# A change to a kernel

A Trainium2 kernel in raw Bass. Each change is traced through the code before it is run; then its result is given, and at the end why.

## The inputs

From the reference program:

~~~python
D_MODEL = 1024
BATCH = 1
SEQ = 512
DEPTH = 2
GRID_W = 64
CTX_LEN = 256
N_MIXERS = 3
DN_ALPHA = (2 * DEPTH) ** 0.25
DN_BETA = (8 * DEPTH) ** -0.25
LN_EPS = 1e-5
RK_HEAD = 64
RK_HEADS = D_MODEL // RK_HEAD
RK_DECAY_LORA = 64
RK_ICLR_LORA = 64
RK_GATE_LORA = 128
RK_DECAY_SCALE = math.exp(-0.5)
RK_GN_EPS = 64e-5
POOL_WINDOWS = (2, 4, 8, 16)
POOL_GROUP = D_MODEL // len(POOL_WINDOWS)
GDN_HEAD = 128
GDN_HEADS = D_MODEL // GDN_HEAD
GDN_CONV = 4
GDN_CHUNK = 64
GDN_NORM_EPS = 1e-6
GDN_IN = 4 * D_MODEL + 4 * GDN_HEADS
D_FF = 2816
N_EXPERTS = 8
TOP_K = 2
D_FF_EXPERT = 1408
N_RWKV_LAYERS = len(range(0, DEPTH, N_MIXERS))
N_POOL_LAYERS = len(range(1, DEPTH, N_MIXERS))
N_GDN_LAYERS = len(range(2, DEPTH, N_MIXERS))
N_DENSE_LAYERS = len(range(0, DEPTH, 2))
N_MOE_LAYERS = len(range(1, DEPTH, 2))
DEPTH_2 = 1
HEAD_DIM = 64
MIX_WIDTH = D_MODEL
WIDTH_A = MIX_WIDTH // 2
WIDTH_B = MIX_WIDTH - WIDTH_A
N_HEADS_A = WIDTH_A // HEAD_DIM
CONV_WIDTH = 3
def setup_inputs(seed=0):
    out = dict(first_inputs(seed))
    for name, value in second_inputs(seed + 1).items():
        if name != "x":
            out[name + "_2"] = value
    return out
def setup_inputs(seed=0):
    import zlib
    import numpy as np
    out = dict(_drawn_inputs(seed))
    spreads = {}
    factors = {'ctx': 5.675,
     'c_ctx': 5.844,
     'rk_w1': 3.408,
     'rk_w2': 3.507,
     'rk_k_k': 6.218,
     'rk_lnx_g': 3.09,
     'rk_lnx_b': 8.0,
     'moe_router_b': 5.662,
     'norm1_g_2': 3.198,
     'q_norm_a_2': 8.0,
     'k_norm_a_2': 8.0,
     'q_norm_b_2': 8.0,
     'k_norm_b_2': 8.0,
     'lambda_q1_2': 3.799,
     'lambda_k1_2': 3.555,
     'lambda_q2_2': 4.277,
     'lambda_k2_2': 3.64,
     'conv_b_2': 5.056}
    for name, (base, spread) in spreads.items():
        noise = np.random.default_rng([zlib.crc32(name.encode()), seed]).standard_normal(out[name].shape)
        drawn = base * np.exp(spread * noise) if base else spread * noise
        out[name] = jnp.asarray(drawn.astype(out[name].dtype))
    for name, factor in factors.items():
        out[name] = (out[name] * factor).astype(out[name].dtype)
    return out
~~~

## The kernel

This version passes the check below. Parts that the changes do not touch are left out, as marked.

~~~python
from contextlib import ExitStack
import numpy as np
from concourse import mybir
from concourse.bass import AP, IndirectOffsetOnAxis, ds
F32 = mybir.dt.float32
I32 = mybir.dt.int32
F32R = mybir.dt.float32r
ALU = mybir.AluOpType
ACT = mybir.ActivationFunctionType
AX = mybir.AxisListType.X
P = 128
D = 1024
KT = D // P
SEQ = 512
# ... lines 15 to 17 left out
BANK = 512
FF = 2816
FT = FF // P
NE = 8
FE = 1408
ET = FE // P
TT = SEQ // P
# ... lines 25 to 33 left out
GRID_W = 64
CH = 64
# ... lines 36 to 40 left out
PADW = 8
LEVELS = (1, 2, 4, 8, 16, 32)
COLS = {}
# ... lines 44 to 50 left out
CONST = {}
# ... lines 52 to 59 left out
    def __init__(self, sem, names, first=0):
        self.sem, self.names, self.next, self.first = sem, list(names), 0, first
        assert len(set(self.names)) == len(self.names)
    def at(self, name, it=0):
        return it * len(self.names) + self.names.index(name) + (1 + self.first)
# ... lines 65 to 68 left out
    def did(self, name):
        assert self.names[self.next % len(self.names)] == name, (name, self.names[self.next % len(self.names)])
        self.next += 1
        return self.sem, 1
class Ring:
    def __init__(self, nc, ctx):
        with nc.sbuf_tensor("w_ring_parts", [P, SLOTS * SLOT], F32R) as self.parts:
# ... lines 76 to 90 left out
    def end(self, n, drains_per_chunk=1):
# ... lines 92 to 95 left out
class Split:
    def __init__(self, nc, ctx, ring, name, width):
        self.nc, self.ring, self.width = nc, ring, width
        hi, lo = (ctx.enter_context(nc.sbuf_tensor(f"sb_{q}_{name}", [P, SLOTS, width], F32R)) for q in ("hi", "lo"))
        self.hi, self.lo = ([t[:, s, :] for s in range(SLOTS)] for t in (hi, lo))
    def leading(self, act, s, trip):
        act.wait_ge(self.ring.loaded[s], (self.ring.fills[s] + trip + 1) * 16)
        self.nc.scalar.activation(self.hi[s], self.ring.buf[s][:, 0:self.width], ACT.Copy).then_inc(
            self.ring.rounded[s], 1)
# ... lines 105 to 108 left out
    def project(self, pe, ps, n, m_tiles, k_tiles, hi, lo, entered):
        ring = self.ring
        def body(s, trip, c):
            pe.wait_ge(ring.split[s], ring.splits[s] + trip + 1)
            pe.wait_ge(ring.drained[s], ring.drained_at(s, trip - 1))
            for m in range(m_tiles):
                out = ps[:, 2 * s + m, :]
                for k in range(k_tiles):
                    at = (k * m_tiles + m) * P
                    w_hi = self.hi[s][:, at:at + P]
                    w_lo = self.lo[s][:, at:at + P]
# ... lines 120 to 127 left out
    def end(self, n):
# ... lines 129 to 131 left out
class Stream:
    EARLY, HALF = 9, FT // 2
    def __init__(self, kernel, ctx, name, up=FT):
        self.nc, self.ring, self.name, self.UP = kernel.nc, kernel.ring, name, up
        self.hi, self.lo = ([ctx.enter_context(self.nc.sbuf_tensor(f"sb_{q}_{name}{i}", [P, 2 * KT * P], F32R)) for i in range(2)]
                            for q in ("hi", "lo"))
        self.w_hi, self.w_lo, self.half, self.x_hi, self.x_lo = (
            kernel.sem(f"{name}_{q}") for q in ("weights_leading", "weights_rest", "half_used", "hidden_leading", "hidden_rest"))
# ... lines 140 to 145 left out
    def leading(self, act, item):
        n, at, width = self.where(item)
        before = item - 2
        if 0 <= before:
            if before >= self.UP and (before - self.UP) % 2 == 0:
                act.wait_ge(self.half, (before - self.UP) // 2 + 1)
            else:
                self.chunk_used(act, self.where(before)[0])
        act.wait_ge(self.ring.loaded[n % SLOTS], (self.ring.fills[n % SLOTS] + n // SLOTS + 1) * 16)
        self.nc.scalar.activation(self.hi[item % 2][:, 0:width], self.ring.buf[n % SLOTS][:, at:at + width], ACT.Copy).then_inc(
            self.w_hi, 1)
    def rest(self, dve, item):
        n, at, width = self.where(item)
        dve.wait_ge(self.w_hi, item + 1)
        self.nc.vector.tensor_tensor(self.lo[item % 2][:, 0:width], self.ring.buf[n % SLOTS][:, at:at + width],
                                     self.hi[item % 2][:, 0:width].bitcast(F32), ALU.subtract).then_inc(self.w_lo, 1)
    def up(self, pe, ps, n, hi, lo, entered=None):
# ... lines 163 to 177 stand in the diff
        s = n % SLOTS
        out = ps[:, 2 * s, :]
        pe.wait_ge(ring.drained[s], ring.drained_at(s, n // SLOTS - 1))
        for b in range(2):
            item = self.UP + 2 * c + b
            w_hi, w_lo = self.hi[item % 2], self.lo[item % 2]
            pe.wait_ge(self.w_lo, item + 1)
# ... lines 185 to 196 left out
    def hidden_rest(self, dve, k, x, lo, hi):
        dve.wait_ge(self.x_hi, k + 1)
        self.nc.vector.tensor_tensor(lo, x, hi.bitcast(F32), ALU.subtract).then_inc(self.x_lo, 1)
class Entry:
    def __init__(self, kernel, ctx, name, src, own, gamma, beta, layer, scale, shift, SQ, R, H, HH=None, HL=None):
        self.k, self.nc, self.src, self.own, self.SQ, self.R, self.H, self.HH, self.HL = kernel, kernel.nc, src, own, SQ, R, H, HH, HL
        self.gamma, self.beta, self.center = gamma, beta, beta is not None
        self.by, self.plus = (kernel.mod[:, layer, at:at + KT, 0] for at in (scale, shift))
# ... lines 205 to 211 stand in the diff
        self.dve_m = kernel.marks(name + "_dve", (["s01", "s23", "s03"] + [f"c{k}" for k in range(KT)] if center else
                                                  ["q7", "q6", "s67", "q5", "s57"]) + ["by"] + ["scaled"] * center + ["plus", "rec"]
                                  + [x for k in range(KT + 2) for x in [f"n{k}"] * (k < KT) + [f"h{k - 2}"] * (k >= 2 and k % 2 == 0)]
                                   * (HH is not None))
    def pool(self):
        if self.center:
            self.nc.gpsimd.tensor_tensor(self.SQ[:, 2, :], self.src[:, 4, :], self.src[:, 5, :], ALU.add).then_inc(
                *self.pool_m.did("s45"))
    def tensor(self, pe, idle=None):
        ps, src, SQ, mean = self.k.ps, self.src, self.SQ, self.k.con("mean")
        if self.center:
            for x, part in enumerate((src[:, 6, :], src[:, 7, :], SQ[:, 2, :], SQ[:, 0, :])):
                if x == 2:
                    pe.wait_ge(self.pool_m.sem, self.pool_m.at("s45"))
                if x == 3:
                    pe.wait_ge(self.dve_m.sem, self.dve_m.at("s03"))
                last = pe.matmul(ps[:, 6, :], mean, part, start=(x == 0), stop=(x == 3))
# ... lines 229 to 240 stand in the diff
            if self.center:
                act.wait_ge(dve_m.sem, dve_m.at(f"c{k}"))
# ... lines 243 to 252 stand in the diff
            act.wait_ge(dve_m.sem, dve_m.at(f"n{k}"))
            S.activation(self.HH[:, k, :], self.own[:, k, :], ACT.Identity, bias=self.cols[:, 1, k:k + 1],
                         scale=self.cols[:, 0, k:k + 1]).then_inc(self.k.s_hi, 1)
# ... lines 256 to 261 stand in the diff
                             scale=self.gamma[:, k:k + 1]).then_inc(*act_m.did(f"x{k}"))
    def vector_sums(self, dve, weights):
        V, SQ, R, src, own, dve_m, act_m, ps = (self.nc.vector, self.SQ, self.R, self.src, self.own, self.dve_m, self.act_m, self.k.ps)
        if self.center:
            for a, b in ((0, 1), (2, 3)):
                V.tensor_tensor(SQ[:, a // 2, :], src[:, a, :], src[:, b, :], ALU.add).then_inc(*dve_m.did(f"s{a}{b}"))
            dve.wait_ge(dve_m.sem, dve_m.at("s23"))
            V.tensor_tensor(SQ[:, 0, :], SQ[:, 0, :], SQ[:, 1, :], ALU.add).then_inc(*dve_m.did("s03"))
            dve.wait_ge(self.pe_m.sem, self.pe_m.at("mean"))
            for k in range(KT):
                V.tensor_tensor(src[:, k, :], src[:, k, :], ps[:, 6, :], ALU.subtract).then_inc(*dve_m.did(f"c{k}"))
        else:
            for k, total in ((7, None), (6, "s67"), (5, "s57")):
                V.tensor_tensor(SQ[:, k, :], src[:, k, :], src[:, k, :], ALU.mult).then_inc(*dve_m.did(f"q{k}"))
                if total:
                    dve.wait_ge(dve_m.sem, dve_m.at(f"q{k}"))
                    V.tensor_tensor(SQ[:, 7, :], SQ[:, 7, :], SQ[:, k, :], ALU.add).then_inc(*dve_m.did(total))
        V.tensor_tensor(self.cols[:, 0, :], self.gamma, self.by, ALU.mult).then_inc(*dve_m.did("by"))
        if self.center:
            V.tensor_tensor(self.cols[:, 1, :], self.beta, self.by, ALU.mult).then_inc(*dve_m.did("scaled"))
            dve.wait_ge(dve_m.sem, dve_m.at("scaled"))
# ... lines 283 to 294 stand in the diff
                dve.wait_ge(act_m.sem, act_m.at(f"h{k}"))
            else:
                dve.wait_ge(self.k.s_hi, self.k.parted + k + 1)
                V.tensor_scalar(self.H[:, k, :], own[:, k, :], self.cols[:, 0, k:k + 1], self.cols[:, 1, k:k + 1], ALU.mult,
                                ALU.add).then_inc(*dve_m.did(f"h{k}"))
                dve.wait_ge(dve_m.sem, dve_m.at(f"h{k}"))
# ... lines 301 to 307 stand in the diff
    def __init__(self, kernel, src, gamma, beta, layer, scale, shift, SQ, R):
        self.k, self.nc, self.src, self.gamma, self.beta, self.SQ, self.R = kernel, kernel.nc, src, gamma, beta, SQ, R
# ... lines 310 to 316 stand in the diff
    def pool(self):
        self.nc.gpsimd.tensor_tensor(self.SQ[:, 2, :], self.src[:, 4, :], self.src[:, 5, :], ALU.add).then_inc(
            *self.pool_m.did("s45"))
    def tensor(self, pe, idle):
        ps, src, SQ, mean = self.k.ps, self.src, self.SQ, self.k.con("mean")
        for x, part in enumerate((src[:, 6, :], src[:, 7, :], SQ[:, 2, :], SQ[:, 0, :])):
            if x == 2:
                pe.wait_ge(self.pool_m.sem, self.pool_m.at("s45"))
            if x == 3:
                pe.wait_ge(self.dve_m.sem, self.dve_m.at("s03"))
            last = pe.matmul(ps[:, 6, :], mean, part, start=(x == 0), stop=(x == 3))
# ... lines 328 to 336 stand in the diff
            act.wait_ge(dve_m.sem, dve_m.at(f"c{k}"))
# ... lines 338 to 344 stand in the diff
                         scale=self.gamma[:, k:k + 1]).then_inc(*act_m.did(f"x{k}"))
    def vector(self, dve, weights):
        V, src, SQ, R, ps, dve_m, act_m = self.nc.vector, self.src, self.SQ, self.R, self.k.ps, self.dve_m, self.act_m
        for a, b in ((0, 1), (2, 3)):
            V.tensor_tensor(SQ[:, a // 2, :], src[:, a, :], src[:, b, :], ALU.add).then_inc(*dve_m.did(f"s{a}{b}"))
        dve.wait_ge(dve_m.sem, dve_m.at("s23"))
        V.tensor_tensor(SQ[:, 0, :], SQ[:, 0, :], SQ[:, 1, :], ALU.add).then_inc(*dve_m.did("s03"))
        dve.wait_ge(self.pe_m.sem, self.pe_m.at("mean"))
        for k in range(KT):
# ... lines 354 to 363 stand in the diff
            V.tensor_scalar(self.k.H[:, k, :], self.k.X[:, k, :], mod[:, self.layer, self.scale + k, 0:1],
                            mod[:, self.layer, self.shift + k, 0:1], ALU.mult, ALU.add).then_inc(*dve_m.did(f"h{k}"))
# ... lines 366 to 376 left out
def load_chunks(sp, ring, src, n, width):
    def body(s, trip, c):
        sp.wait_ge(ring.used[s], ring.used_at(s, trip - 1))
        sp.dma_start(ring.buf[s][:, 0:width], src[ds(c, 1), :, :].rearrange("a p n -> (a p) n")).then_inc(
            ring.loaded[s], 16)
    over_chunks(sp, n, body)
def project(pe, ring, ps, n, m_tiles, k_tiles, moving, width=BANK, between=None):
# ... lines 384 to 393 left out
class Kernel:
# ... lines 395 to 398 left out
    def sb(self, ctx, name, *shape):
        return ctx.enter_context(self.nc.sbuf_tensor("sb_" + name, [P, *shape], F32))
    def right(self, ctx, name):
        return ctx.enter_context(self.nc.sbuf_tensor("sb_" + name, [P, KT, SEQ], F32, side="right"))
    def before(self, name, *shape):
        with self.nc.sbuf_tensor(f"sb_{name}", [P, *shape], F32) as early:
            pass
        return early
    def shared(self, ctx, name, *shape):
        with self.nc.sbuf_tensor(f"sb_{name}", [P, *shape], F32) as whole:
            pass
        return whole, ctx.enter_context(self.nc.sbuf_tensor(f"sb_{name}_rest", [P, *shape], F32R))
    def marks(self, name, names, first=0):
        return Marks(self.sem(name), names, first)
    def sem(self, name):
        sem = self.nc.alloc_semaphore(name=name)
# ... lines 415 to 421 left out
        a = COLS[name][0] + i
        return self.par[:, a:a + n]
# ... lines 424 to 432 stand in the diff
            ctx = self.ctx
            self.ring = Ring(nc, ctx)
            self.par = self.sb(ctx, "params", NCOL)
            self.cst = self.sb(ctx, "consts", KEPT)
            self.mod = self.sb(ctx, "mod", 3, 48, 2)
            self.tiny = self.sb(ctx, "tiny", 8)
            self.cs = self.sb(ctx, "c_silu", 3, KT, 2)
            self.ps = ctx.enter_context(nc.psum_tensor("ps", [P, 8, BANK], F32))
# ... lines 441 to 444 left out
            self.s_hi, self.s_lo, self.parted = self.sem("parts_leading"), self.sem("parts_rest"), 0
# ... lines 446 to 460 left out
    def rwkv(self):
        YG = xr = self.B0
        with ExitStack() as mix:
# ... lines 464 to 467 left out
            with ExitStack() as parts:
                XKL, XVL, XVH = (parts.enter_context(self.nc.sbuf_tensor(f"sb_{n}", [P, KT, TOK], F32R)) for n in ("xk_lo", "xv_lo", "xv_hi"))
# ... lines 470 to 475 left out
    def opening(self, h, xx, xk, xv, xr, TW, TA, TG, s_wr, KV1, s_kst, XKL, XVL, XVH):
        nc, A, ring, ps, mod = self.nc, self.A, self.ring, self.ps, self.mod
        S, V, G = nc.scalar, nc.vector, nc.gpsimd
        NR, NADA = KT // 2, 8
        R = SEQ // GRID_W
# ... lines 481 to 485 left out
        dve_m = self.marks("mix_dve", [f"{q}{k}" for q in ("xw", "xa", "xk") for k in range(KT)] + ["xg"]
                           + [f"xv{k}" for k in range(KT)] + ["xr"])
        pe_m = self.marks("mix_pe", [f"{q}{k}" for q in ("w", "a") for k in range(KT)] + ["g"])
        act_m = self.marks("mix_act", ["w", "a", "g"])
# ... lines 490 to 494 left out
        CHUNK = 2 * KT * P
        raw = [ring.all[:, 2 * b * CHUNK:(2 * b + 1) * CHUNK] for b in range(2)]
        w_lo = [ring.parts[:, 2 * b * CHUNK:(2 * b + 1) * CHUNK] for b in range(2)]
        w_hi = [ring.parts[:, (2 * b + 1) * CHUNK:(2 * b + 2) * CHUNK] for b in range(2)]
        with ExitStack() as st:
            KV0, row = self.sb(st, "kv0", 2, TOK), self.sb(st, "ada_row", 4, BANK)
            KV = (KV0, KV1)
            XKH = st.enter_context(nc.sbuf_tensor("sb_xk_hi", [P, KT, TOK], F32R))
            XH, XL, whole = (XKH, XVH), (XKL, XVL), (xk, xv)
            lw = [b[:, :, :].rearrange("p a n -> p (a n)")[:, 0:KT * P] for b in (KV0, KV1, row)]
            first = [ring.buf[s][:, 0:2048] for s in range(3)]
# ... lines 506 to 620 left out
                    def weights(c):
                        act.wait_ge(s_in[c], 32)
                        if c >= 2:
                            act.wait_ge(s_kd, c - 1)
                            act.wait_ge(s_vd, c - 1)
                        S.activation(w_hi[c % 2], raw[c % 2], ACT.Copy).then_inc(s_wh, 1)
# ... lines 627 to 716 left out
                    def weights(c):
                        dve.wait_ge(s_wh, c + 1)
                        V.tensor_tensor(w_lo[c % 2], raw[c % 2], w_hi[c % 2].bitcast(F32), ALU.subtract).then_inc(s_wl, 1)
# ... lines 720 to 778 left out
    def pairs(self, TW, TA, TG, YG, xr, s_wr, s_kst):
        nc, A, ring, ps = self.nc, self.A, self.ring, self.ps
        V, S, G = nc.vector, nc.scalar, nc.gpsimd
# ... lines 782 to 898 left out
        with ExitStack() as st:
# ... lines 900 to 931 left out
            with nc.Block() as block:
# ... lines 933 to 1104 left out
                                pe.wait_ge(o_act.sem, o_act.at("root", p - 2))
# ... lines 1106 to 1110 left out
                            pe.wait_ge(o_act.sem, o_act.at("root", p - 2))
# ... lines 1112 to 1120 left out
                                    pe.wait_ge(f_act.sem, f_act.at("root", p + 2))
# ... lines 1122 to 1159 left out
                        def at(d):
                            return slice(chunk_at(n, d), chunk_at(n, d) + CH)
# ... lines 1162 to 1167 left out
                                pe.wait_ge(f_pool.sem, f_pool.at("R", p))
# ... lines 1169 to 1329 left out
                            act.wait_ge(o_pe.sem, o_pe.at("var", p))
# ... lines 1331 to 1383 left out
                def _(dve):
# ... lines 1385 to 1394 left out
                                    dve.wait_ge(f_pool.sem, f_pool.at("R", p - 1))
# ... lines 1396 to 1400 left out
                            dve.wait_ge(f_act.sem, f_act.at("root", p))
# ... lines 1402 to 1410 left out
                    def output(x, p):
                        if x == "yc":
                            dve.wait_ge(o_pe.sem, o_pe.at("mean", p))
                            return V.tensor_tensor(YS[:, 1, :], YS[:, 0, :], ps[:, 6, :], ALU.subtract)
                        lo, hi = OUT_CUTS[int(x[3])]
                        dve.wait_ge(o_act.sem, o_act.at("root", p))
# ... lines 1417 to 1419 left out
                    for kind, p, x in plan:
# ... lines 1421 to 1456 left out
                        elif head == "Z":
                            dve.wait_ge(pe_c.sem, pe_c.at(x, p))
                            end = PE2[:, u, 0, chunk_at(n, 0) // CH:chunk_at(n, 0) // CH + 1]
# ... lines 1460 to 1468 left out
    def residual(self, name, src, n, m_tiles, k_tiles, moving, layer, gate, alpha, load_x=None, parts=False):
        with ExitStack() as st:
            split = None
            if parts:
                split = Split(self.nc, st, self.ring, name, m_tiles * k_tiles * P)
                split.whole = [moving(k) for k in range(k_tiles)]
                split.x_hi, split.x_lo = (st.enter_context(self.nc.sbuf_tensor(f"sb_{name}_{q}", [P, k_tiles, SEQ], F32R))
# ... lines 1476 to 1482 left out
    def residual_block(self, name, src, n, m_tiles, k_tiles, moving, layer, gate, alpha, load_x, split):
        nc, ring, ps, X = self.nc, self.ring, self.ps, self.X
        T = X if alpha is None else self.T
        V = nc.vector
        width = m_tiles * k_tiles * P
        s_a = self.sem(name + "_scaled") if alpha is not None else None
        s_x = self.sem(name + "_x_in") if load_x is not None else None
        with nc.Block() as block:
# ... lines 1491 to 1527 left out
            def _(dve):
                if split:
                    for k in range(k_tiles):
                        dve.wait_ge(self.s_hi, self.parted + k + 1)
                        V.tensor_tensor(split.x_lo[:, k, :], split.whole[k], split.x_hi[:, k, :].bitcast(F32),
                                        ALU.subtract).then_inc(self.s_lo, 1)
# ... lines 1534 to 1548 left out
    def norm(self, name, src, gamma, beta, layer, scale, shift):
        with ExitStack() as st:
            SQ, R = self.sb(st, name + "sq", KT, SEQ), self.sb(st, name + "r", SEQ)
            whole = Norm(self, src, gamma, beta, layer, scale, shift, SQ, R)
            with self.nc.Block() as block:
                @block.gpsimd
                def _(pool):
# ... lines 1556 to 1562 stand in the diff
                @block.vector
                def _(dve):
                    whole.vector(dve, lambda: None)
    def rwkv_out(self):
        self.residual("wo", self.A["w_o"], 4, 2, KT, lambda k: self.B0[:, k, :], 0, 16, ALPHA, load_x=self.A["xT"], parts=True)
    def ffn(self):
        nc, A, ring, ps, H, X, mod = self.nc, self.A, self.ring, self.ps, self.H, self.X, self.mod
        S, V = nc.scalar, nc.vector
# ... lines 1571 to 1577 left out
        with ExitStack() as st:
# ... lines 1579 to 1613 left out
            FEAT = st.enter_context(nc.sbuf_tensor("sb_ffn_features", [P, 2 * KT, SEQ], F32R))
            HH, HL = FEAT[:, 0:KT, :], FEAT[:, KT:2 * KT, :]
            NORM = self.before("ffn_squares", KT + 1, SEQ)
            EARLY = st.enter_context(nc.sbuf_tensor("sb_ffn_early", [P, flow.EARLY, SEQ], F32R))
            enter = Entry(self, st, "ln00", self.T, self.T, self.col("lng", 0, 8), self.col("lnb", 0, 8), 0, 32, 24,
# ... lines 1619 to 1623 left out
            def whole(k):
                return HID[:, k, :]
            with nc.Block() as block:
                @block.sync
                def _(sp):
                    for s, trip, c in steps(FT + KT):
# ... lines 1630 to 1634 left out
                        if c == 6:
                            sp.wait_ge(self.s_lo, self.parted + KT)
# ... lines 1637 to 1649 left out
                def _(pe):
                    enter.tensor(pe)
                    for c in range(FT):
                        flow.up(pe, ps, c, lambda k: HH[:, k, :], lambda k: HL[:, k, :], (self.s_lo, self.parted))
# ... lines 1654 to 1656 left out
                        flow.down(pe, ps, c, hidden_hi, hidden_lo)
                        if c:
                            ada_sum(pe, UP + c - 1)
# ... lines 1660 to 1668 stand in the diff
                            act.wait_ge(enter.act_m.sem, enter.act_m.at(f"x{KT - 1}"))
                            S.activation(X[:, :, :], X[:, :, :], ACT.Copy, scale=ALPHA).then_inc(s_scaled, 1)
                        flow.chunk_used(act, c)
                        act.wait_ge(ring.drained[s], ring.drained_at(s, trip - 1))
                        S.activation(G[:, s, :], ps[:, 2 * s, :], ACT.Silu).then_inc(silu_m[s], 1)
                    for k in range(flow.EARLY, FT):
                        if k == flow.HALF:
                            flow.leading(act, FT + 1)
                        flow.hidden_leading(act, k, whole(k), hidden_hi(k))
                    for item in range(FT + 2, FT + 2 * KT):
                        flow.leading(act, item)
# ... lines 1680 to 1688 stand in the diff
                            flow.hidden_rest(dve, c - 2, whole(c - 2), hidden_lo(c - 2), hidden_hi(c - 2))
                        dve.wait_ge(silu_m[s], trip + 1)
                        V.tensor_tensor(whole(c), G[:, s, :], ps[:, 2 * s + 1, :], ALU.mult).then_inc(ring.drained[s], 1)
# ... lines 1692 to 1718 left out
    def pool(self):
        nc, ring, ps, X, T = self.nc, self.ring, self.ps, self.X, self.T
        V, S = nc.vector, nc.scalar
        R, WIDE = SEQ // GRID_W, GRID_W + 2 * PADW
# ... lines 1723 to 1726 left out
        dve_m = self.marks("pool_dve", [f"n{k}" for k in order] + [x for g in groups for x in
                                                                  [f"s{g}.{i}" for i in range(g + 1)] + [f"mean{g}", f"pooled{g}"]] + ["gps"])
        act_m = self.marks("pool_act", [f"h{k}" for k in order] + [f"x{k}" for k in order])
        Q = self.B0
        with ExitStack() as st:
# ... lines 1732 to 1734 left out
            NORM = self.sb(st, "pool_squares", KT + 1, SEQ)
            enter = Entry(self, st, "ln01", X, X, self.col("lng", 8, 8), self.col("lnb", 8, 8), 1, 8, 0,
# ... lines 1737 to 1739 left out
            with nc.Block() as block:
# ... lines 1741 to 1749 left out
                def _(act):
                    enter.scalar_sums(act, lambda: None)
                    for k in order:
                        act.wait_ge(dve_m.sem, dve_m.at(f"n{k}"))
                        S.activation(pad[:, k, :, inside], grid(X[:, k, :]), ACT.Identity, bias=enter.cols[:, 1, k:k + 1],
                                     scale=enter.cols[:, 0, k:k + 1]).then_inc(*act_m.did(f"h{k}"))
                    for k in order:
                        S.activation(X[:, k, :], X[:, k, :], ACT.Identity, bias=enter.beta[:, k:k + 1],
                                     scale=enter.gamma[:, k:k + 1]).then_inc(*act_m.did(f"x{k}"))
                    for k in order:
                        act.wait_ge(act_m.sem, act_m.at(f"x{k}"))
# ... lines 1761 to 1767 stand in the diff
                        pe.wait_ge(dve_m.sem, dve_m.at(f"pooled{g}"))
                        for m in range(2):
                            for k in range(2):
# ... lines 1771 to 1774 left out
                @block.vector
                def _(dve):
                    def mine(name):
# ... lines 1778 to 1784 stand in the diff
                        a = pad[:, 2 * g:2 * g + 2, :, :]
                        for i, (lo, back, ahead) in enumerate(((1, 1, 0), (2, 1, 1), (4, 2, 2), (8, 4, 4))[0:g + 1]):
                            b = sums[i % 2]
                            hi = WIDE - ahead - (0, 1, 2, 4)[i]
# ... lines 1789 to 1800 left out
                        last.then_inc(*dve_m.did(f"mean{g}"))
# ... lines 1802 to 1824 left out
    def experts(self):
        nc, A, ring, ps, H = self.nc, self.A, self.ring, self.ps, self.H
# ... lines 1827 to 1835 left out
        V, S = nc.vector, nc.scalar
# ... lines 1837 to 1849 left out
        pe_m = trip_marks("moe_pe", [f"up{c}" for c in range(5)] + ["t0", "up5", "up6", "t1", "up7", "t2", "x0", "x1"]
                          + [f"down{j}" for j in range(DOWN)])
        act_m = trip_marks("moe_act", [f"silu{c}" for c in range(5)] + ["t0", "silu5", "silu6", "t1", "silu7", "t2", "x0", "x1"]
                           + [f"y{j}" for j in range(DOWN)])
        dve_m = trip_marks("moe_dve", [f"hid{c}" for c in range(5)] + ["t0", "hid5", "hid6", "t1", "hid7", "t2", "x0", "x1"])
# ... lines 1855 to 1857 left out
        with ExitStack() as st:
            def parted(name, *shape):
                return (st.enter_context(nc.sbuf_tensor(f"sb_{name}_{q}", [P, *shape], F32R)) for q in ("hi", "lo"))
# ... lines 1861 to 1864 left out
            with nc.sbuf_tensor("sb_moe_w_first", [P, SLOT], F32):
                SQ = self.before("moe_squares", KT + 1, SEQ)
            WH, WL = parted("moe_w", SLOTS, SLOT)
            whole = Norm(self, self.T, self.col("lng", 16, 8), self.col("lnb", 16, 8), 1, 32, 24, SQ[:, 0:KT, :], SQ[:, KT, :])
            raw = [*ring.buf, *(t[:, :, :].rearrange("p k n -> p (k n)")[:, 0:SLOT] for t in (self.B0, self.H, self.T))]
            L = self.sb(st, "logit", TT, NE)
# ... lines 1871 to 1873 left out
            rank, E, Z, mx, first, second, sel, row, tmp, tmp2, tmp3, tmp4, jump = (
# ... lines 1875 to 1879 left out
            cnt, nt, start, end, base = (self.sb(st, n, NE) for n in ("rcntx", "rnt", "rstart", "rend", "rbase"))
# ... lines 1881 to 1889 left out
            with nc.Block() as block:
# ... lines 1891 to 1932 left out
                def _(pe):
# ... lines 1934 to 1938 left out
                    def turn_hidden(b, i):
                        pe.wait_ge(dve_m.sem, dve_m.at(f"hid{min(UP - 1, ((4 * b + 4) * P - 1) // HCOL)}", i))
                        for k in range(4 * b, min(4 * b + 4, ET)):
                            last = pe.transpose(ps[:, HTB[b], (k % 4) * P:(k % 4 + 1) * P], HR[:, k * P:(k + 1) * P],
                                                self.con("id"))
                        last.then_inc(*pe_m.did(f"t{b}"))
                    def three(out, x_hi, x_lo, w_hi, w_lo, first, end):
                        pe.matmul(out, x_lo, w_hi, start=first, stop=False)
                        pe.matmul(out, x_hi, w_lo, start=False, stop=False)
                        return pe.matmul(out, x_hi, w_hi, start=False, stop=end)
# ... lines 1949 to 1955 stand in the diff
                    last.then_inc(s_l, 1)
                    for t in range(TT):
# ... lines 1958 to 2030 left out
                def _(act):
                    def leading(c, i):
                        s, at = slot_at(c, i)
                        r, n = raw_at(c, i)
                        act.wait_ge(loaded[r], (n + 1) * 16)
                        S.activation(WH[:, s, :], raw[r], ACT.Copy).then_inc(rounded[s], 1)
                    def ahead(c, i):
                        act.wait_ge(pe_m.sem, pe_m.at(mark_of[c - 1], i) if c else pe_m.at(mark_of[ROUND - 1], i - 1))
                        leading((c + 2) % ROUND, i + (c + 2) // ROUND)
# ... lines 2040 to 2121 left out
                    V.tensor_scalar(first[:, :, :], rank[:, :, :], 0.5, None, ALU.is_lt).then_inc(*did("first"))
# ... lines 2123 to 2148 left out
                    V.tensor_tensor(end[:, :], start[:, :], nt[:, :], ALU.add).then_inc(*did("end"))
# ... lines 2150 to 2247 left out
    def collect(self):
        nc, A, ps, T, X = self.nc, self.A, self.ps, self.T, self.X
        V, S = nc.vector, nc.scalar
# ... lines 2251 to 2253 left out
        dve_m = self.marks("collect_dve", [f"{q}{t}" for t in range(TT) for q in ("a", "b")])
# ... lines 2255 to 2293 left out
    def attention(self):
        nc, A, ring, ps, X, T, H, mod = self.nc, self.A, self.ring, self.ps, self.X, self.T, self.H, self.mod
        V, S = nc.vector, nc.scalar
        with ExitStack() as st:
            NORM = self.before("qkv_squares", KT + 1, SEQ)
# ... lines 2299 to 2309 left out
    def qkv(self, QK, VV, lam, NORM, s_g):
        nc, A, ring, ps, H = self.nc, self.A, self.ring, self.ps, self.H
        V, S = nc.vector, nc.scalar
# ... lines 2313 to 2320 left out
        with nc.sbuf_tensor("sb_qkv_hh", [P, KT, SEQ], F32R, side="right") as HH:
            with nc.sbuf_tensor("sb_qkv_hl", [P, KT, SEQ], F32R, side="right") as HL:
                pass
        self.T, self.B0 = self.right(self.t, "t_more"), self.right(self.b, "b0_more")
        with ExitStack() as st:
            SQ, R = H, self.sb(st, "qk_r", SEQ)
# ... lines 2327 to 2329 left out
            enter = Entry(self, st, "rms1", self.X, H, self.col("n1g", 0, 8), None, 2, 8, 0, NORM[:, 0:KT, :], NORM[:, KT, :], H, HH, HL)
            with nc.Block() as block:
# ... lines 2332 to 2352 left out
                def _(pe):
                    def three(out, x_hi, x_lo, w_hi, w_lo, first, end):
                        pe.matmul(out, x_hi, w_lo, start=first, stop=False)
                        pe.matmul(out, x_lo, w_hi, start=False, stop=False)
                        return pe.matmul(out, x_hi, w_hi, start=False, stop=end)
# ... lines 2358 to 2366 left out
                    def squares(lo, hi):
# ... lines 2368 to 2371 left out
                    def spreads(lo):
                        for i in range(lo, lo + 4):
# ... lines 2374 to 2376 left out
                            pe.matmul(ps[:, i % 4, :], spread[j:j + 32, i, :], R[j:j + 32, :], start=True, stop=True).then_inc(s_sp, 1)
                    enter.tensor(pe)
                    for c in range(NQ):
# ... lines 2380 to 2392 stand in the diff
                            for b in range(2):
                                last = pe.matmul(ps[0:12, 6 + b, :], tab[0:33, :], oh[0:33, b * BANK:(b + 1) * BANK],
                                                 start=True, stop=True)
                            last.then_inc(s_b[1], 1)
                        if c == 4:
                            pe.wait_ge(lam_d.sem, lam_d.at("prod"))
                            pe.wait_ge(s_b[2], 2)
                            pe.matmul(ps[:, 6, 0:2], self.con("ones"), lam[:, 0:2], start=True, stop=True).then_inc(lam_p, 1)
                    pe.wait_ge(flow.w_lo, NQ + 1)
# ... lines 2402 to 2408 left out
                    pe.wait_ge(flow.w_lo, NQ + 2)
# ... lines 2410 to 2412 left out
                    pe.wait_ge(flow.w_lo, NQ + 3)
# ... lines 2414 to 2480 left out
    def heads(self, QK, VV, lam, O, s_g):
        nc, ps = self.nc, self.ps
        V, S, G = nc.vector, nc.scalar, nc.gpsimd
# ... lines 2484 to 2486 left out
        OUT, OUTB, WIDE = 6, 7, 5
# ... lines 2488 to 2516 left out
        pe_m, act_m, dve_m = self.marks("at_pe", pe_names), self.marks("at_act", act_names), self.marks("at_dve", dve_names)
        pool_m = self.marks("at_pool", [f"q{t}.{kind}" for t in range(TT) for kind in (1, 0)])
        s_gain = self.sem("gain_scaled")
        with ExitStack() as st:
# ... lines 2521 to 2529 left out
            gain, mean, scale = self.sb(st, "out_gain", 1), self.sb(st, "out_mean", 2, TT), self.sb(st, "out_scale", TT, TT)
# ... lines 2531 to 2724 left out
    def convffn(self):
        nc, A, ring, ps, X, H, mod = self.nc, self.A, self.ring, self.ps, self.X, self.H, self.mod
        V, S = nc.vector, nc.scalar
# ... lines 2728 to 2732 left out
        with ExitStack() as st:
# ... lines 2734 to 2738 left out
            NORM = self.before("conv_squares", KT + 1, SEQ)
# ... lines 2740 to 2841 left out
def _blocks(w, width, dtype=np.float32):
# ... lines 2843 to 2850 left out
        lo, hi = CONST[name]
# ... lines 2852 to 2879 left out
        lo, hi = COLS[name]
# ... lines 2881 to 2975 left out
~~~

## The check

Each version is built for the chip and then run in the instruction-level simulator with its race detector on. The run must end, and the outputs must be finite and agree with the reference within bounds. A version can fail by a data race, a semaphore race, a deadlock, NaN or inf, wrong values, a read of memory that it has not written, or a refusal by the build. The simulator fills memory that was never written with NaN and refuses most reads of bytes that still belong to an earlier tile. The race detector takes semaphore waits and drains, with what follows from them, as order. Queue order serves between TensorE's matmuls and transposes, except in the row-tile case below; on another engine it does not order a compute instruction's write after an earlier compute instruction's read, whatever the distance. It also counts as data races, when nothing orders them, two engines on one PSUM bank and 32-partition quadrant, reads included; two matmuls from different row tiles of one tiling mode into one bank and quadrant; and two Pool instructions in which different Q7 cores both read or both write the same 16 partitions, the cores being counted from each operand's start partition. A wait on an engine's compute instruction covers its earlier compute instructions. Most reads of SBUF or PSUM bytes last written under another tensor's name are refused, padding included.

## Change 1, to the kernel above

~~~diff
--- before.py
+++ after.py
@@ -163,15 +163,14 @@
         ring, s, w_hi, w_lo = self.ring, n % SLOTS, self.hi[n % 2], self.lo[n % 2]
         pe.wait_ge(self.w_lo, n + 1)
         pe.wait_ge(ring.drained[s], ring.drained_at(s, n // SLOTS - 1))
-        for m in range(2):
-            out = ps[:, 2 * s + m, :]
-            for k in range(KT):
-                at = (2 * k + m) * P
-                if entered and n == 0 and m == 0:
-                    pe.wait_ge(entered[0], entered[1] + k + 1)
-                pe.matmul(out, w_hi[:, at:at + P], lo(k), start=(k == 0), stop=False)
-                pe.matmul(out, w_lo[:, at:at + P], hi(k), start=False, stop=False)
-                last = pe.matmul(out, w_hi[:, at:at + P], hi(k), start=False, stop=(k == KT - 1))
+        by_tile = entered and n == 0
+        for k, m in ([(k, m) for k in range(KT) for m in range(2)] if by_tile else [(k, m) for m in range(2) for k in range(KT)]):
+            out, at = ps[:, 2 * s + m, :], (2 * k + m) * P
+            if by_tile and m == 0:
+                pe.wait_ge(entered[0], entered[1] + k + 1)
+            pe.matmul(out, w_hi[:, at:at + P], lo(k), start=(k == 0), stop=False)
+            pe.matmul(out, w_lo[:, at:at + P], hi(k), start=False, stop=False)
+            last = pe.matmul(out, w_hi[:, at:at + P], hi(k), start=False, stop=(k == KT - 1))
         last.then_inc(ring.used[s], 1)
     def down(self, pe, ps, c, hi, lo):
         ring, n = self.ring, self.UP + c
@@ -205,7 +204,7 @@
         self.cols = kernel.sb(ctx, name + "_cols", 2, KT)
         self.squares = range(KT if self.center else 5)
         center = self.center
-        self.pe_m = kernel.marks(name + "_pe", ["mean"] * center + ["var"])
+        self.pe_m = kernel.marks(name + "_pe", ["mean"] * center + ["var", "wide"])
         self.pool_m = kernel.marks(name + "_pool", ["s45"] * center)
         self.act_m = kernel.marks(name + "_act", [f"q{k}" for k in self.squares] + ["root"] + [f"h{k}" for k in range(1, KT, 2)] * (HH is not None)
                                   + [f"x{k}" for k in range(KT)] * (center and HH is not None))
@@ -229,12 +228,16 @@
             last.then_inc(*self.pe_m.did("mean"))
         for k in self.squares:
             pe.wait_ge(self.act_m.sem, self.act_m.at(f"q{k}"))
-            last = pe.matmul(ps[:, 7, :], mean, SQ[:, k, :], start=(k == 0), stop=(k == KT - 1))
+            last = self.k.quarter_sums(pe, SQ[:, k, :], k == 0, k == KT - 1)
+            self.k.keep_warm(pe, 0, 1, P)
         if not self.center:
             pe.wait_ge(self.dve_m.sem, self.dve_m.at("s57"))
-            last = pe.matmul(ps[:, 7, :], mean, SQ[:, 7, :], start=False, stop=True)
+            last = self.k.quarter_sums(pe, SQ[:, 7, :], False, True)
         last.then_inc(*self.pe_m.did("var"))
-        self.k.keep_warm(pe, *(idle or (5, 7 if self.center else 9)))
+        self.k.keep_warm(pe, 0, 2)
+        pe.wait_ge(self.dve_m.sem, self.dve_m.at("rec"))
+        self.k.quarter_spread(pe, self.R).then_inc(*self.pe_m.did("wide"))
+        self.k.keep_warm(pe, 0, idle or 5)
     def scalar_sums(self, act, weights):
         S, dve_m, act_m = self.nc.scalar, self.dve_m, self.act_m
         for k in self.squares:
@@ -243,10 +246,10 @@
             S.activation(self.SQ[:, k, :], self.src[:, k, :], ACT.Square).then_inc(*act_m.did(f"q{k}"))
         weights()
         act.wait_ge(self.pe_m.sem, self.pe_m.at("var"))
-        S.activation(self.R[:, :], self.k.ps[:, 7, :], ACT.Sqrt,
+        S.activation(self.R[:, 0:P], self.k.ps[:, 7, 0:P], ACT.Sqrt,
                      bias=self.k.tiny[:, 0:1] if self.center else self.k.tiny[:, 2:3]).then_inc(*act_m.did("root"))
         act.wait_ge(dve_m.sem, dve_m.at("plus"))
-    def scalar(self, act, weights):
+    def scalar(self, act, weights, ahead=None):
         S, dve_m, act_m = self.nc.scalar, self.dve_m, self.act_m
         self.scalar_sums(act, weights)
         for k in range(KT):
@@ -256,6 +259,8 @@
             if k % 2:
                 S.activation(self.H[:, k, :], self.own[:, k, :], ACT.Identity, bias=self.cols[:, 1, k:k + 1],
                              scale=self.cols[:, 0, k:k + 1]).then_inc(*act_m.did(f"h{k}"))
+        if ahead:
+            ahead()
         if self.center:
             for k in range(KT):
                 S.activation(self.k.X[:, k, :], self.own[:, k, :], ACT.Identity, bias=self.beta[:, k:k + 1],
@@ -283,12 +288,15 @@
             V.tensor_tensor(self.cols[:, 1, :], self.cols[:, 1, :], self.plus, ALU.add).then_inc(*dve_m.did("plus"))
         else:
             V.tensor_copy(self.cols[:, 1, :], self.plus).then_inc(*dve_m.did("plus"))
-        weights()
+        if self.center:
+            weights()
         dve.wait_ge(act_m.sem, act_m.at("root"))
-        V.reciprocal(R[:, :], R[:, :]).then_inc(*dve_m.did("rec"))
-        dve.wait_ge(dve_m.sem, dve_m.at("rec"))
+        V.reciprocal(R[:, 0:P], R[:, 0:P]).then_inc(*dve_m.did("rec"))
+        if not self.center:
+            weights()
+        dve.wait_ge(self.pe_m.sem, self.pe_m.at("wide"))
     def vector(self, dve, weights):
-        V, R, src, own, dve_m, act_m = self.nc.vector, self.R, self.src, self.own, self.dve_m, self.act_m
+        V, src, own, dve_m, act_m = self.nc.vector, self.src, self.own, self.dve_m, self.act_m
         self.vector_sums(dve, weights)
         def whole(k):
             if k % 2:
@@ -301,7 +309,7 @@
             V.tensor_tensor(self.HL[:, k, :], self.H[:, k, :], self.HH[:, k, :].bitcast(F32), ALU.subtract).then_inc(self.k.s_lo, 1)
         for k in range(KT + 2):
             if k < KT:
-                V.tensor_tensor(own[:, k, :], src[:, k, :], R[:, :], ALU.mult).then_inc(*dve_m.did(f"n{k}"))
+                V.tensor_tensor(self.k.quarters(own[:, k, :]), self.k.quarters(src[:, k, :]), self.k.factor(), ALU.mult).then_inc(*dve_m.did(f"n{k}"))
             if k >= 2:
                 whole(k - 2)
 class Norm:
@@ -310,7 +318,7 @@
         self.layer, self.scale, self.shift = layer, scale, shift
         tiles = range(KT)
         self.pe_m, self.act_m, self.dve_m, self.pool_m = (Marks(sem, names, at) for sem, names, at in zip(kernel.norm_sems, (
-            ["mean", "var"], [f"q{k}" for k in tiles] + ["root"] + [f"x{k}" for k in tiles],
+            ["mean", "var", "wide"], [f"q{k}" for k in tiles] + ["root"] + [f"x{k}" for k in tiles],
             ["s01", "s23", "s03"] + [f"c{k}" for k in tiles] + ["rec"] + [f"n{k}" for k in tiles] + [f"h{k}" for k in tiles],
             ["s45"]), kernel.normed))
         kernel.normed = [at + len(m.names) for at, m in zip(kernel.normed, (self.pe_m, self.act_m, self.dve_m, self.pool_m))]
@@ -328,9 +336,13 @@
         last.then_inc(*self.pe_m.did("mean"))
         for k in range(KT):
             pe.wait_ge(self.act_m.sem, self.act_m.at(f"q{k}"))
-            last = pe.matmul(ps[:, 7, :], mean, SQ[:, k, :], start=(k == 0), stop=(k == KT - 1))
+            last = self.k.quarter_sums(pe, SQ[:, k, :], k == 0, k == KT - 1)
+            self.k.keep_warm(pe, 0, 1, P)
         last.then_inc(*self.pe_m.did("var"))
-        self.k.keep_warm(pe, 5, idle)
+        self.k.keep_warm(pe, 0, 2)
+        pe.wait_ge(self.dve_m.sem, self.dve_m.at("rec"))
+        self.k.quarter_spread(pe, self.R).then_inc(*self.pe_m.did("wide"))
+        self.k.keep_warm(pe, 0, idle)
     def scalar(self, act, weights):
         S, src, dve_m, act_m = self.nc.scalar, self.src, self.dve_m, self.act_m
         for k in range(KT):
@@ -338,7 +350,7 @@
             S.activation(self.SQ[:, k, :], src[:, k, :], ACT.Square).then_inc(*act_m.did(f"q{k}"))
         weights()
         act.wait_ge(self.pe_m.sem, self.pe_m.at("var"))
-        S.activation(self.R[:, :], self.k.ps[:, 7, :], ACT.Sqrt, bias=self.k.tiny[:, 0:1]).then_inc(*act_m.did("root"))
+        S.activation(self.R[:, 0:P], self.k.ps[:, 7, 0:P], ACT.Sqrt, bias=self.k.tiny[:, 0:1]).then_inc(*act_m.did("root"))
         for k in range(KT):
             act.wait_ge(dve_m.sem, dve_m.at(f"n{k}"))
             S.activation(self.k.X[:, k, :], src[:, k, :], ACT.Identity, bias=self.beta[:, k:k + 1],
@@ -354,10 +366,10 @@
             V.tensor_tensor(src[:, k, :], src[:, k, :], ps[:, 6, :], ALU.subtract).then_inc(*dve_m.did(f"c{k}"))
         weights()
         dve.wait_ge(act_m.sem, act_m.at("root"))
-        V.reciprocal(R[:, :], R[:, :]).then_inc(*dve_m.did("rec"))
-        dve.wait_ge(dve_m.sem, dve_m.at("rec"))
+        V.reciprocal(R[:, 0:P], R[:, 0:P]).then_inc(*dve_m.did("rec"))
+        dve.wait_ge(self.pe_m.sem, self.pe_m.at("wide"))
         for k in range(KT):
-            V.tensor_tensor(src[:, k, :], src[:, k, :], R[:, :], ALU.mult).then_inc(*dve_m.did(f"n{k}"))
+            V.tensor_tensor(self.k.quarters(src[:, k, :]), self.k.quarters(src[:, k, :]), self.k.factor(), ALU.mult).then_inc(*dve_m.did(f"n{k}"))
         mod = self.k.mod
         for k in range(KT):
             dve.wait_ge(act_m.sem, act_m.at(f"x{k}"))
@@ -424,9 +436,23 @@
     def con(self, name, i=0, n=P):
         a = CONST[name][0] + i
         return self.cst[:, a:a + n] if a < KEPT else self.masks[:, a - KEPT:a - KEPT + n]
-    def keep_warm(self, pe, bank, products):
+    def keep_warm(self, pe, bank, products, width=BANK):
         for _ in range(products):
-            pe.matmul(self.ps[:, bank, :], self.con("ones"), self.cst[:, 0:BANK], start=True, stop=True)
+            pe.matmul(self.ps[:, bank, 0:width], self.con("ones"), self.cst[:, 0:width], start=True, stop=True)
+    def quarter_sums(self, pe, squares, first, end):
+        for j in range(TT):
+            last = pe.matmul(self.ps[32 * j:32 * j + 32, 7, 0:P], self.con("mean", 0, 32), squares[:, j * P:(j + 1) * P],
+                             start=first, stop=end)
+        return last
+    def quarter_spread(self, pe, factor):
+        for j in range(TT):
+            last = pe.matmul(self.ps[:, 2 + j, 0:P], self.con("ones")[32 * j:32 * j + 1, :], factor[32 * j:32 * j + 1, 0:P],
+                             start=True, stop=True)
+        return last
+    def quarters(self, x):
+        return x.rearrange("p (a n) -> p a n", n=P)
+    def factor(self):
+        return self.ps[:, 2:2 + TT, 0:P]
     def build(self):
         nc = self.nc
         with self.ctx:
@@ -1556,7 +1582,7 @@
                     whole.pool()
                 @block.tensor
                 def _(pe):
-                    whole.tensor(pe, 14)
+                    whole.tensor(pe, 9)
                 @block.scalar
                 def _(act):
                     whole.scalar(act, lambda: None)
@@ -1660,9 +1686,10 @@
                     ada_sum(pe, NB - 1)
                 @block.scalar
                 def _(act):
-                    enter.scalar(act, lambda: flow.leading(act, 0))
+                    enter.scalar(act, lambda: flow.leading(act, 0), lambda: flow.leading(act, 1))
                     for s, trip, c in steps(FT):
-                        flow.leading(act, c + 1)
+                        if c:
+                            flow.leading(act, c + 1)
                         if 1 <= c <= flow.EARLY:
                             flow.hidden_leading(act, c - 1, whole(c - 1), hidden_hi(c - 1))
                         if c == 12:
@@ -1680,9 +1707,10 @@
                 @block.vector
                 def _(dve):
                     enter.vector(dve, lambda: flow.rest(dve, 0))
-                    dve.wait_ge(enter.act_m.sem, enter.act_m.at(f"x{KT - 1}"))
                     for s, trip, c in steps(FT):
                         flow.rest(dve, c + 1)
+                        if c == 0:
+                            dve.wait_ge(enter.act_m.sem, enter.act_m.at(f"x{KT - 1}"))
                         if 4 <= c < 4 + UP:
                             ada_scale(dve, c - 4)
                         if 2 <= c < flow.EARLY + 2:
@@ -1761,7 +1789,7 @@
                         S.activation(T[:, k, :], X[:, k, :], ACT.Copy, scale=ALPHA).then_inc(s_a, 1)
                 @block.tensor
                 def _(pe):
-                    enter.tensor(pe, (0, 18))
+                    enter.tensor(pe, 14)
                     pe.wait_ge(s_w, 16)
                     pe.wait_ge(act_m.sem, act_m.at(f"h{order[0]}"))
                     for g in groups:
@@ -1778,7 +1806,7 @@
                         dve.wait_ge(dve_m.sem, dve_m.at(name))
                     enter.vector_sums(dve, lambda: None)
                     for k in order:
-                        V.tensor_tensor(X[:, k, :], X[:, k, :], enter.R[:, :], ALU.mult).then_inc(*dve_m.did(f"n{k}"))
+                        V.tensor_tensor(self.quarters(X[:, k, :]), self.quarters(X[:, k, :]), self.factor(), ALU.mult).then_inc(*dve_m.did(f"n{k}"))
                     dve.wait_ge(s_zero, 2)
                     for g in groups:
                         dve.wait_ge(act_m.sem, act_m.at(f"h{2 * g + 1}"))
@@ -1949,7 +1977,7 @@
                     whole.tensor(pe, 2)
                     pe.wait_ge(s_rc, 80)
                     pe.matmul(ps[:, 6, 0:P], self.con("ones"), before[:, :], start=True, stop=True).then_inc(s_number, 1)
-                    self.keep_warm(pe, 5, 3)
+                    self.keep_warm(pe, 0, 3)
                     for k in range(KT):
                         pe.wait_ge(whole.dve_m.sem, whole.dve_m.at(f"h{k}"))
                         last = pe.matmul(ps[0:NE, 4, :], rw[:, k * NE:(k + 1) * NE], H[:, k, :], start=(k == 0), stop=(k == KT - 1))
@@ -2380,13 +2408,13 @@
                         s = c % SLOTS
                         pe.wait_ge(flow.w_lo, c + 1)
                         pe.wait_ge(ring.drained[s], ring.drained_at(s, c // SLOTS - 1))
-                        for m in range(2):
-                            for k in range(KT):
-                                at = (2 * k + m) * P
-                                if c == 0 and m == 0:
-                                    pe.wait_ge(self.s_lo, self.parted + k + 1)
-                                last = three(ps[:, 2 * s + m, :], flow.hi[c % 2][:, at:at + P], flow.lo[c % 2][:, at:at + P],
-                                             HH[:, k, :], HL[:, k, :], k == 0, k == KT - 1)
+                        for k, m in ([(k, m) for k in range(KT) for m in range(2)] if c == 0 else
+                                     [(k, m) for m in range(2) for k in range(KT)]):
+                            at = (2 * k + m) * P
+                            if c == 0 and m == 0:
+                                pe.wait_ge(self.s_lo, self.parted + k + 1)
+                            last = three(ps[:, 2 * s + m, :], flow.hi[c % 2][:, at:at + P], flow.lo[c % 2][:, at:at + P],
+                                         HH[:, k, :], HL[:, k, :], k == 0, k == KT - 1)
                         last.then_inc(ring.used[s], 1)
                         if c == 2:
                             pe.wait_ge(s_b[0], 32)
~~~

### Trace

1. The diff, in order:
- `Stream.up`: chunk 0 is walked k-outer, m-inner into banks 0 and 1.
- `Entry` and `Norm` marks: `"wide"` is added to `pe_m`.
- `tensor`: bank 7 is filled by `quarter_sums`, fillers go to bank 0, there is a wait on `rec`, then `quarter_spread` into banks 2 to 5.
- `scalar_sums` and `Norm.scalar`: the root covers `R[:, 0:P]`. `Entry.scalar` gains `ahead`.
- `vector_sums` and `Norm.vector`: the reciprocal is narrowed and DVE waits on `wide`. Without center, `weights()` moves after the reciprocal.
- The n products read `self.k.factor()`.
- New helpers are added. Idle counts change for `norm` (9) and `pool` (14), and the experts filler moves to bank 0.
- ffn: `leading(1)` moves before the x writes, and the x7 wait on DVE moves after `rest(1)`.
- qkv: chunk 0 is reordered in the same way as `up`.

2. `up`, n=0. Pairs run (0,0),(0,1),(1,0)…(7,1). Bank 0 opens at (0,0) and bank 1 at (0,1), each with `start=(k == 0)`. They are separate banks, so neither start clears the other's bits (the Trainium skill's PSUM page: a zero region is one bank by the written quadrants). The wait `entered[1] + k + 1` sits at m=0 and covers m=1 of the same k. `at=(2*k+m)*P` ends at 15*128, inside 2048. `last` is (7,1), the final matmul, so `used` is incremented after all reads. For n=1 and above the old order returns. The qkv loop is identical in form with `three`.

3. `quarter_sums`: for j=0..3 the output is partitions 32j..32j+31 of bank 7, columns 0..127. The stationary is [128,32] and the moving operand is `squares[:, 128j:128j+128]`. K=128 and M=32 match the output shape, and the start partitions 0/32/64/96 are legal column tiles. Is one quadrant's group cleared by another's `start`? On k=0 four starts hit four different quadrants, and the skill's PSUM page makes groups in different quadrants of one bank independent. The filler between k steps starts in bank 0 only, so bank 7 keeps its bits. All four use every row, so no two row tiles meet.

4. Does `var` cover everything? With center, `last` is the j=3 matmul of k=7. The filler is issued after it, and `last` still names the sum. Without center, k runs 0..4 with `end` False throughout, then `SQ[:, 7, :]` closes the group with stop=True after `s57`, which folds q7, q6 and q5. The mean is 8 tiles in both cases. The row sum depends on "mean" having equal columns; it already supplied one mean to all 128 output partitions, so its first 32 columns serve.

5. Root: ACT reads `ps[:, 7, 0:P]`, all 128 partitions written. `R` partition p holds tokens of quarter p//32. The reciprocal is in place on the same 128 columns after `root`. Columns 128..511 of R are no longer written; the printed readers of R are the reciprocal and `quarter_spread`, which take 0:P. The pool's `enter.R[:, :]` reader is replaced too.

6. `quarter_spread`: stationary `con("ones")[32j:32j+1, :]` is [1,128], moving is R row 32j [1,128], and the output is bank 2+j, 128 partitions. Both operands start at 32j, which is a legal row group. These are four different row tiles; do two meet in one bank? The banks are 2, 3, 4 and 5, so no. PE waits on `rec` before reading R. `wide` is on the last one, and the check lets a wait on it cover its earlier ones.

7. The product: `quarters(src)` is [P,4,128], and `factor()` is `ps[:, 2:6, 0:P]`, [P,4,128] with a step of 512. Token 128a+n meets bank 2+a column n, which is row 32a of R, tokens of quarter a. There is one PSUM input on DVE, allowed. DVE waits on `wide` in both classes. The removed wait on `rec` is implied: `wide` comes after PE has waited on it.

8. Cycle check. Entry: DVE rec needs ACT root, which needs PE var, which needs ACT q. PE spread needs rec, and DVE n0 needs wide. ACT `weights()` runs before its wait on var and needs only ring loads. Without center the moved `weights()` waits on `w_hi` 1, already issued on ACT before root. PE chunk 0 waits on `w_lo` 1 only after the spread. There is no cycle. Marks order: `did("mean")`, `did("var")`, `did("wide")` follows the names; `kernel.normed` advances by `len(m.names)`, now 3, so a second Norm starts after all increments.

9. Who next writes banks 2 to 5 while DVE still reads the factor? In ffn, PE chunk 1 goes to banks 2 and 3. Before it, chunk 0 waited on `entered[1] + 8`, which is HL tile 7, issued in DVE trip k=9 after n7. That orders it. Chunk 0 uses banks 0 and 1, disjoint from DVE's reads. In qkv the same wait stands with `self.parted + k + 1`. In pool, PE waits on `pooled{g}`, issued after every n. In experts, the logits go to bank 4 after `h0`, and Norm issues all n before any h. The experts filler in bank 5 would have met those reads; it now goes to bank 0. The trailing fillers in `tensor` also use bank 0.

10. Bank 6 in experts is rewritten by the `before` product. PE has waited on `rec`, which follows c7, the last reader of the mean. Closed.

11. Memory reuse. In ffn the squares area has 9*512 columns and `EARLY` also has 9*512 in the same place. `EARLY[8]` lies on R, whose last reader is now PE. ACT's `hidden_leading` comes after a silu product, hence after PE chunk 0, hence after the spread. In experts the squares area starts one slot in: R is at 2816+4096=6912, inside `WH` slot 2 if `SLOTS` is 3. ACT's `leading` for that slot comes after its waits on the n products, which follow DVE's wait on `wide`, so PE's read is done. The experts DVE lines are left out and not guessed at.

12. ffn `ahead`: ACT issues leading(0) at weights, leading(1) after h7, then x0..x7. In the loop c=0 skips, c=1 issues item 2, so each item appears once and `w_hi` counts stay in step. Item 1 has before=-1, so it has no reuse wait, and it needs `loaded[1]` of the first trip. DVE: rest(0), then in c=0 rest(1), waiting on `w_hi` 2, then the x7 wait. Did that wait guard `lo[1]`? Its own buffer had no earlier user in this stream, and the hidden tile write `whole(0)`, a candidate for sharing T's bytes, still comes after the wait. `c == 12` keeps its x7 wait for X.

13. Callers: `idle or 5` needs an integer. Printed calls give none, 14, 9 and 2. The tuple is gone from pool. convffn's call is left out.

14. Weighing. The riskiest new access is DVE reading banks 2 to 5 while PE goes on. It is closed by the `wide` wait before it and, after it, by `pe.wait_ge(entered[0], entered[1] + k + 1)` and the experts' `h0` wait. Residual doubt lies in left-out convffn and qkv lines and in the builder's view of one-row operands at partition 96. The forecast is that this version passes.

Verdict before the run: it passes the check (chance of passing: 87 in 100).

### Result

The version passed the check. It also gave the right result on a Trainium2 chip.

## Why change 1 passed

A near version failed with a data race:

~~~text
PsumBankConflict: PSUM bank conflict (core 0): DVE READ(ps) and the earlier PE WRITE(ps) both use PSUM bank 5, partitions 0-31, and nothing orders them: the earlier instruction is PE instruction #10898 and engine DVE is only synchronized with PE instructions through #10892.
Prior Instruction I-21434 :  PE Matmult out=[dt.float32@ps_set+2560:[[4096, 128], [1, 512]]] in=[dt.float32@sb_consts_set:[[896, 128], [1, 512]], dt.float32@sb_consts_set+512:[[896, 128], [1, 128]]] start_tensor_calc=True stop_tensor_calc=True tile_size=(128, 128) tile_position=(0, 0) 
[cut]
~~~

From that version to this one:

~~~diff
--- before.py
+++ after.py
@@ -1978,5 +1978,5 @@
                     pe.wait_ge(s_rc, 80)
                     pe.matmul(ps[:, 6, 0:P], self.con("ones"), before[:, :], start=True, stop=True).then_inc(s_number, 1)
-                    self.keep_warm(pe, 5, 3)
+                    self.keep_warm(pe, 0, 3)
                     for k in range(KT):
                         pe.wait_ge(whole.dve_m.sem, whole.dve_m.at(f"h{k}"))
~~~

The risky access is DVE's product `src[:, k, :]` times `self.k.factor()`, which reads `self.ps[:, 2:2 + TT, 0:P]`, banks 2 to 5, on all partitions. DVE enters it after `dve.wait_ge(self.pe_m.sem, self.pe_m.at("wide"))`. That wait orders PE work up to `quarter_spread` and nothing that PE issues later.

In the experts, PE runs on without waiting for DVE's products: two idle fillers, the `before` product into bank 6, then three fillers. With `self.keep_warm(pe, 5, 3)` those fillers write bank 5 while DVE may still read its factor there. The message says this: PE #10898, full tile, bank 5, against DVE synchronized only through #10892, likely the spread that carries `wide`. With `self.keep_warm(pe, 0, 3)` the fillers write bank 0. The next write into the factor's banks, the logits in bank 4, follows the wait on `h{k}`, and `Norm.vector` issues every `n` product before any `h`.

The old kernel had the bank 5 filler too, but its products read `R[:, :]` in SBUF, so DVE read nothing in bank 5.

The deciding rule is the PSUM page's: two engines on one bank and quadrant need an order, reads included. The message applies it.

The trace in hindsight. The forecast was right. Step 9 decided it: it named who next writes banks 2 to 5 and said that the experts filler in bank 5 "would have met those reads", which the near version's message confirms. Step 10 closed bank 6, also written after the spread.

Step 11 rested on left-out lines (the slot size, `SLOTS`, the experts' ACT and DVE writes), step 4 on unseen contents of "mean", and step 13 left convffn's call unseen. The pass, in the simulator and on the chip, settles the step 14 doubts for these builds and inputs, one-row operands at partition 96 among them.

To carry over. When a factor moves from SBUF into PSUM banks, list every later PE write to those banks, warm-up fillers included, and find for each a wait on the reader's completion. The wait that lets the reader start does not order the writes that come after it.
